# A change to a kernel

A Trainium2 kernel in raw Bass. Each change is traced through the code before it is run; then its result is given, and at the end why.

## The inputs

From the reference program:

~~~python
D_MODEL = 1024
BATCH = 1
SEQ = 512
DEPTH = 1
HEAD_DIM = 64
DIL_GROUPS = ((128, 1), (512, 4), (2048, 16))
DIL_HEADS_PER_GROUP = 4
N_DIL_HEADS = DIL_HEADS_PER_GROUP * len(DIL_GROUPS)
N_SB_HEADS = 8
DIL_WIDTH = N_DIL_HEADS * HEAD_DIM
DIL_OUT_WIDTH = DIL_HEADS_PER_GROUP * HEAD_DIM
SB_WIDTH = N_SB_HEADS * HEAD_DIM
D_FF = 4 * D_MODEL
BLOCK = 128
RMS_EPS = 1e-6
NEG_INF = -1e30
IN_COLS = 3 * DIL_WIDTH + 3 * SB_WIDTH + 2 * D_MODEL
SPLITS = (DIL_WIDTH, 2 * DIL_WIDTH, 3 * DIL_WIDTH,
          3 * DIL_WIDTH + SB_WIDTH, 3 * DIL_WIDTH + 2 * SB_WIDTH, 3 * DIL_WIDTH + 3 * SB_WIDTH,
          3 * DIL_WIDTH + 3 * SB_WIDTH + D_MODEL)
CHUNK = 64
N_META = 16
EPS = 1e-6
POOL_WIDTH = 512
POOL_GROUPS = 4
POOL_GROUP_DIM = POOL_WIDTH // POOL_GROUPS
POOL_WINDOWS = (2, 4, 8, 16)
GLA_HEADS = 4
GLA_DK = 64
GLA_DV = 128
GLA_KEY = GLA_HEADS * GLA_DK
GLA_VAL = GLA_HEADS * GLA_DV
GLA_GATE_RANK = 16
GLA_TAU = 16.0
D_FF_2 = 4 * D_MODEL
def setup_inputs(seed=0):
    out = dict(first_inputs(seed))
    for name, value in second_inputs(seed + 1).items():
        if name != "x":
            out[name + "_2"] = value
    return out
def setup_inputs(seed=0):
    import zlib
    import numpy as np
    out = dict(_drawn_inputs(seed))
    spreads = {}
    factors = {'norm_mix_g': 4.122,
     'b_gate': 8.0,
     'b_gate_2': 3.797,
     'gla_norm_2': 4.107,
     'norm_mlp_g': 4.287}
    for name, (base, spread) in spreads.items():
        noise = np.random.default_rng([zlib.crc32(name.encode()), seed]).standard_normal(out[name].shape)
        drawn = base * np.exp(spread * noise) if base else spread * noise
        out[name] = __import__('jax').numpy.asarray(drawn.astype(out[name].dtype))
    for name, factor in factors.items():
        out[name] = (out[name] * factor).astype(out[name].dtype)
    return out
~~~

## The kernel

This version passes the check below. Parts that the changes do not touch are left out, as marked.

~~~python
from contextlib import ExitStack
import concourse.bass as bass
from concourse import mybir
F32 = mybir.dt.float32
F32R = mybir.dt.float32r
I32 = mybir.dt.int32
BF16 = mybir.dt.bfloat16
U32 = mybir.dt.uint32
ALU = mybir.AluOpType
ACT = mybir.ActivationFunctionType
AX_X = mybir.AxisListType.X
P = 128
DM = 1024
KT = DM // P
S1 = 512
# ... lines 16 to 21 left out
D_FF = 4 * DM
CHUNKS = D_FF // DM
NEG = -1.0e30
EPS = 1.0e-6
HB = 256
B11, T1, T2_, T3, T4, B21, B22 = range(7)
# ... lines 28 to 55 left out
def make_loads():
# ... lines 57 to 68 left out
    wide("w_in", 3 * DIL_W + 3 * SB_W + DM, 8)
# ... lines 70 to 74 left out
    for c in range(CHUNKS):
        wide("mlp_in", c * DM, 8)
# ... lines 77 to 89 left out
    wide("w_in_2", 2064 + DM, 8)
# ... lines 91 to 94 left out
    for c in range(CHUNKS):
        wide("mlp_in_2", c * DM, 8)
# ... lines 97 to 129 left out
def build(nc, d):
# ... lines 131 to 133 left out
    for p, (_, _, kt, n, t) in enumerate(loads):
        for i in range(n):
            slab[t + i] = (p, i, kt, n)
    def weight_view(name, at, kt, cols):
        if name == "pool_mix":
            return d["w_pool_mix_2"][0].rearrange("g c e -> c g e")
        if name in ("mlp_out", "mlp_out_2"):
            c, i = at
            w = d["w_mlp_out" if name == "mlp_out" else "w_ff2_2"][0]
            return w[c * DM:(c + 1) * DM, i * 256:(i + 1) * 256].rearrange("(k p) n -> p k n", p=P)
# ... lines 144 to 148 left out
    with ctx:
        def sb(name, shape, dt=F32):
            return ctx.enter_context(nc.sbuf_tensor(name, shape, dt))
        def sem(name):
            return ctx.enter_context(nc.semaphore(name))
# ... lines 154 to 156 left out
        raw = sb("raw", [P, 2, 2 * DM])
        wh, wl = sb("wh", [P, 2, DM], F32R), sb("wl", [P, 2, DM], F32R)
# ... lines 159 to 171 left out
        with nc.sbuf_tensor("arena", [P, AR], F32) as arena:
            pass
        with ExitStack() as inner:
            Hl = inner.enter_context(nc.sbuf_tensor("Hl", [P, 4, 7 * HB], F32R))
            Sh = inner.enter_context(nc.sbuf_tensor("Sh", [P, 3 * S1], F32R))
            Sl = inner.enter_context(nc.sbuf_tensor("Sl", [P, 3 * S1], F32R))
            zf = inner.enter_context(nc.sbuf_tensor("zf", [P, 2048 + 3072 + 2304 + 1280], F32))
        W2h, W2l = sb("W2h", [P, KT, DM], F32R), sb("W2l", [P, KT, DM], F32R)
        late = sb("late", [P, 3 * DM])
        ps = ctx.enter_context(nc.psum_tensor("ps", [P, 8, 512], F32))
# ... lines 182 to 204 left out
        Vs = [SQ[:, :, :].rearrange("p a b -> p (a b)")[:, 0:DM].rearrange("p (c x) -> p c x", c=4),
              F[:, :, :].rearrange("p a b -> p (a b)")[:, 0:DM].rearrange("p (c x) -> p c x", c=4)]
# ... lines 207 to 241 left out
        raw2, g_row = late[:, 0:2 * DM], late[:, 2 * DM:3 * DM]
# ... lines 243 to 250 left out
        w_landed = [sem("w_landed0"), sem("w_landed1")]
# ... lines 252 to 255 left out
        hi_ready, lo_ready = sem("hi_ready"), sem("lo_ready")
        slab_done, evac_done = sem("slab_done"), sem("evac_done")
# ... lines 258 to 287 left out
            sem("gu_psum"), sem("u_ready"), sem("u_abs"), sem("u_exp"), sem("u_ln"), sem("la_ready"),
            sem("bs_ready"), sem("ebe_ready"))
        vr_psum, vr_copied = sem("vr_psum"), sem("vr_copied")
        d_ready, d_abs, d_exp, qk_ready, mm_done, sc_done = (
            sem("d_ready"), sem("d_abs"), sem("d_exp"), sem("qk_ready"), sem("mm_done"), sem("sc_done"))
        kn_psum, kn_copied, kv_psum, st_done = sem("kn_psum"), sem("kn_copied"), sem("kv_psum"), sem("st_done")
        o_step, o_sq, o_ms, o_sqrt, o_rstd, o_copied, o_turned = (
            sem("o_step"), sem("o_sq"), sem("o_ms"), sem("o_sqrt"), sem("o_rstd"), sem("o_copied"),
            sem("o_turned"))
        win_done = sem("win_done")
# ... lines 298 to 305 stand in the diff
            sem("hid_sq"), sem("t_diff"), sem("t4_diff"), sem("hid_hi"), sem("hid_lo"))
        w2_landed, w2_slot, w2_hi, w2_lo, g_landed = (
            sem("w2_landed"), sem("w2_slot"), sem("w2_hi"), sem("w2_lo"), sem("g_landed"))
        y_sq, y_low, y_eps_ready, y_ms, y_sqrt, y_rstd = (
            sem("y_sq"), sem("y_low"), sem("y_eps_ready"), sem("y_ms"), sem("y_sqrt"), sem("y_rstd"))
        y_left, y_right, out_done = sem("y_left"), sem("y_right"), sem("out_done")
        def dense_psum(t, kind):
            if kind == ONE:
                return ps[:, t % 2, :]
            bank = 2 * ((t + 1) % 2)
# ... lines 316 to 324 left out
            return ap.rearrange("p (a b) -> p a b", a=2) if kind == ALL else ap
        def flat(bank):
            return ps[:, bank:bank + 2, :].rearrange("p a b -> p (a b)")
        def width(kind):
            return S2 if kind == ALL else S1
        def raw_half(p_slot, half, kt, n):
            return raw[:, p_slot, 0:kt * n * P].rearrange("p (k n) -> p k n", k=kt)[
                :, :, half * P:(half + 1) * P]
        T_TOK = T2_MLP + 16 * (CHUNKS - 1) + 8
        W2_AT = {2: (0,), 3: (1,), 5: (2,), 6: (3, 4), 7: (5,)}
# ... lines 335 to 348 stand in the diff
            buf = AA if which == ONE else BB
            return buf[:, :, :, :].rearrange("p a k n -> p (a k n)")[:, 0:4 * 7 * HB].rearrange("p (k n) -> p k n", k=4)
        def hidden_part(t, k, b, n=1):
            return t[:, k, b * HB:(b + n) * HB]
        def so_far(which, per_chunk):
            return per_chunk * (CHUNKS - 1) if which == REAL else 0
        def quarter(p, o, kappa):
            return raw[:, p % 2, :].rearrange("p (k n) -> p k n", k=KT)[:, 4 * kappa:4 * kappa + 4, o * P:(o + 1) * P]
        def lower_pair(p):
# ... lines 358 to 360 left out
        def blk(ap):
            return ap.rearrange("p (k n) -> p k n", k=4)
        def pair_banks(q):
            base = 4 * (q % 2)
            return base + 2, base, base + 3, base + 1
# ... lines 366 to 379 left out
        def lr_slab(col):
            return w_slab(wh, T2_LR % 2, KT)[:, :, col:col + 16]
# ... lines 382 to 419 left out
        MLPS = {ONE: (T_MLP, N_HID, first_mlp), REAL: (T2_MLP, N2_HID, second_mlp)}
        block = ctx.enter_context(nc.Block())
        @block.sync
        def _(sp):
# ... lines 424 to 445 left out
            def mlp_loads(which, w1, w2):
                t0, _, p0 = MLPS[which]
                with sp.Fori(0, CHUNKS - 1) as c:
                    for i in range(8):
                        sp.wait_ge(lo_ready, t0 + 16 * c + 2 * i - 2)
                        if i < 4:
                            src = w1[:, bass.ds(c * DM + i * 256, 256)]
                        else:
                            src = w2[bass.ds(c * DM, DM), (i - 4) * 256:(i - 3) * 256]
# ... lines 455 to 477 left out
            def load_w2(i, landed):
                w2 = d["w_ff2_2"][0][(CHUNKS - 1) * DM:CHUNKS * DM, i * 256:(i + 1) * 256]
# ... lines 480 to 484 left out
            sp.dma_start(g_row, d["norm_final_2"].rearrange("(o n) -> o n", o=1).to_broadcast([P, DM]))\
# ... lines 486 to 500 left out
        def _(pool):
# ... lines 502 to 511 left out
            def convert_first(q, done):
                pool.wait_ge(w_first[q], 16)
                pool.tensor_copy(first_weights(wh, q), first_raw(q)).then_inc(done, 1)
# ... lines 515 to 540 left out
            def strassen_sums(which):
                t0, _, p0 = MLPS[which]
                pool.memset(mids, 0.0).then_inc(mids_zero, 1)
# ... lines 544 to 551 left out
                pool.tensor_tensor(x[:, :, 0, 1], x[:, :, 0, 1], mids[:, :, 0:HB], ALU.add).then_inc(x_combined, 1)
                pool.tensor_tensor(x[:, :, 1, 0], x[:, :, 1, 0], mids[:, :, 0:HB], ALU.subtract).then_inc(x_combined, 1)
                pool.tensor_tensor(x[:, :, 1, 1], x[:, :, 1, 1], mids[:, :, 0:HB], ALU.subtract).then_inc(x_combined, 1)
                pool.wait_ge(x_combined, n + 3)
                pool.tensor_tensor(x[:, :, 1, 1], x[:, :, 1, 1], mids[:, :, HB:2 * HB], ALU.subtract).then_inc(x_combined, 1)
                pool.wait_ge(x_combined, n + 4)
            def s13_sums(which, c, q):
                w = d["w_mlp_out" if which == ONE else "w_ff2_2"][0]
                u = so_far(which, 4) + 4 * c + q
                S3, S1_ = third(q), first(q)
                rows, cols = w[c * DM:(c + 1) * DM, :], slice(q * 256, (q + 1) * 256)
                right = slice(q * 256 + P, (q + 1) * 256)
# ... lines 564 to 570 stand in the diff
                pool.wait_ge(s13_base, 32 * u + 32)
                for kappa, s in ((0, S3), (1, S1_)):
                    pool.dma_start(blk(sums[:, s]), rows[kappa * S1:(kappa + 1) * S1, right]
                                   .rearrange("(k p) n -> p k n", p=P), accum_op=ALU.add).then_inc(s13_sum[q % 2], 16)
            after(pool.memset(masks[:, :, :], 1.0))
            for i, b in enumerate((32, 16, 8, 4, 2, 1)):
                for h in range(2):
                    v = masks[64 * h:64 * h + 64, i, :].rearrange("p (a b) -> p a b", b=b)
                    after(pool.affine_select(out=v, in_=v, compare_op=ALU.is_ge, fill=0.0, base=0,
                                             pattern=[[-b, CH // b], [0, b]], channel_multiplier=1))
# ... lines 581 to 618 left out
            done = 0
            for g in range(4):
# ... lines 621 to 626 left out
                for k in range(g + 1):
# ... lines 628 to 632 left out
                    done += 1
                    pool.wait_ge(win_done, done)
# ... lines 635 to 638 left out
        def _(act):
            act.dma_start(grow[0:KT, :], d["norm_mix_g"][0].rearrange("(a b) -> a b", b=P)).then_inc(gain_in, 16)
            def convert(t):
# ... lines 642 to 646 left out
                if t >= 2:
                    act.wait_ge(slab_done, t - 1)
                if t == T2_LR:
                    act.activation(lr_slab(0), raw_slab(t)[:, :, 0:16], ACT.Copy).then_inc(hi_ready, 1)
                else:
                    act.activation(w_slab(wh, t % 2, kt), raw_slab(t), ACT.Copy).then_inc(hi_ready, 1)
            def split(n, dst, src):
                act.wait_ge(f_ready, staged(n))
                act.activation(dst, src, ACT.Copy).then_inc(hi_split, 1)
# ... lines 656 to 661 left out
            def feed(norm, n, m, col, kind, dst=None, ready=None):
                if ready is not None:
                    ready()
                if m == KT - 1:
                    square(norm, m, kind)
                act.activation((Ah if dst is None else dst)[:, m, 0:width(kind)], X[:, m, S2 - width(kind):S2],
                               ACT.Copy, scale=vecT[:, col + m:col + m + 1]).then_inc(hi_split, 1)
# ... lines 669 to 677 left out
            def strassen_chunk(which, c):
                t0, _, p0 = MLPS[which]
                Hh, t = hidden_high(which), t0 + 16 * c
                squares, diffs, fourths = (so_far(which, n) + n * c for n in (8, 8, 4))
                pairs, blocks = so_far(which, 4) + 4 * c, so_far(which, 24) + 24 * c
                def slab_weights(j):
                    i = j // 2
                    if j % 2 == 0:
                        act.wait_ge(w_landed[(p0 + i) % 2], landed_count(p0, i) + 64 * c)
                    act.activation(w_slab(wh, j % 2, KT), raw_half((p0 + i) % 2, j % 2, KT, 2), ACT.Copy)\
                       .then_inc(hi_ready, 1)
# ... lines 689 to 703 stand in the diff
                    k = j % 4
                    f = first_half(k)[:, 0:3:2] if j < 4 else second_half[:, 3:5]
                    if j < 6:
                        act.wait_ge(slab_done, t + j + 1)
# ... lines 708 to 713 stand in the diff
                    if j < 4:
                        act.activation(hidden_part(Hh, k, B11, 2), first_half(k)[:, 0:2].rearrange("p b n -> p (b n)"),
                                       ACT.Copy).then_inc(hid_hi, 1)
# ... lines 717 to 731 stand in the diff
                for q in range(4):
                    done = blocks + 6 * q
# ... lines 734 to 745 stand in the diff
                        act.wait_ge(blk_done, done + 4)
                        act.wait_ge(w_landed[p0 % 2], landed_count(p0, 8) + 64 * c)
                        act.activation(w_slab(wh, 0, KT), raw_half(p0 % 2, 0, KT, 2), ACT.Copy).then_inc(hi_ready, 1)
                        act.wait_ge(slab_done, t + 16)
                        act.activation(w_slab(wh, 1, KT), raw_half(p0 % 2, 1, KT, 2), ACT.Copy).then_inc(hi_ready, 1)
            def mlp_last():
                t0, n0, w = T_MLP + 16 * (CHUNKS - 1), N_HID, width(ONE)
                for j in range(16):
                    t = t0 + j
                    if j < 7:
                        convert(t + 2)
                    if j < 8:
                        split(n0 + j, Ah[:, j, 0:w], F[:, (n0 + j) % 2, 0:w])
                    else:
# ... lines 760 to 769 left out
                        act.activation(Bh[:, m, META:S2], x, ACT.Copy, scale=gain2[:, m:m + 1])\
                           .then_inc(hi_split, 1)
                        if m == 0:
                            act.activation(Bh[:, :, 0:META], meta2, ACT.Copy).then_inc(meta_hi, 1)
# ... lines 774 to 782 left out
            def w2_high(i):
# ... lines 784 to 787 left out
                act.activation(w2_slab(W2h, i), raw2_half(i), ACT.Copy).then_inc(w2_hi, 1)
            def mlp_tokens():
                for j in range(8):
# ... lines 791 to 794 left out
                    act.activation(Bh[:, j, 0:S1], F[:, (N2_HID + j) % 2, 0:S1], ACT.Copy).then_inc(hi_split, 1)
                    for i in W2_AT.get(j, ()):
                        w2_high(i)
                for g in range(8):
                    a, t = g % 4, T_TOK + g
                    act.wait_ge(slab_done, t + 1)
# ... lines 801 to 806 left out
                    if g >= 4:
# ... lines 808 to 811 left out
                        act.activation(out_tile(a)[:, 0:S1], out_tile(a)[:, 0:S1], ACT.Copy, scale=r).then_inc(y_left, 1)
            act.preload_act_table(ACT.Sqrt)
            act.wait_ge(gain_ready, 1)
            def x_copy(m):
                act.wait_ge(act_ready, N_MIX + m + 1)
                act.activation(X[:, m, META:S2], ps[:, X_BANKS[m % 6], :], ACT.Copy).then_inc(xt_copied_act, 1)
            def x_hi(m):
                act.wait_ge(xt_psum, m + 1)
                act.activation(Ah[:, m, 0:S1], ps[:, X_BANKS[m % 6], :], ACT.Copy,
# ... lines 821 to 834 left out
            for a in range(4):
# ... lines 836 to 841 left out
                act.activation(SQ[:, :, :].rearrange("p a b -> p (a b)")[:, 0:DM], xnat[:, a, :], ACT.Square,
# ... lines 843 to 845 left out
            def v_copy(i, dst):
                act.wait_ge(vtrans_done, i + 1)
                act.activation(dst, ps[:, 6 + i % 2, :].rearrange("p (a b) -> p a b", a=4), ACT.Copy)\
                   .then_inc(vnat_copied, 1)
            for t in range(T_QKV_A + 3, T_GATE_A):
                convert(t + 1)
                if t == T_QKV_A + 9:
                    act.wait_ge(vec_ready, 1)
                    act.activation(halfb[:, :], vecT[:, B_GATE:B_GATE + 16], ACT.Copy, scale=0.5)\
# ... lines 855 to 861 left out
            def dil_exp(u):
                _, jp, _, w, c1 = dil_unit(u)
# ... lines 864 to 870 left out
            def dil_copy(u):
                n, _, _, _, c1 = dil_unit(u)
# ... lines 873 to 876 left out
                act.activation(PT[:, :, 0:ncol], ps[:, 4:6, 0:ncol], ACT.Copy).then_inc(pt_copied, 1)
            def dil_scale(u):
                _, jp, _, w, c1 = dil_unit(u)
                ncol = c1 + 2 * w
                act.wait_ge(rden_done, u + 1)
                for b in range(2):
                    x = 2 * u + b
                    act.activation(Lg[u % 2][:, b, 0:ncol], Lg[u % 2][:, b, 0:ncol], ACT.Copy,
                                   scale=stat[:, 3, x:x + 1]).then_inc(p_norm, 1)
            def oa_hi_copy(k):
                act.wait_ge(pv_done, 2 * k + 2)
                act.activation(oa_view(Bh, 3 - k), oT_view(k), ACT.Copy).then_inc(oa_hi, 1)
# ... lines 889 to 918 left out
            def sb_copy(w):
# ... lines 920 to 923 left out
                act.activation(PTb[:, :, 0:nk], ps[:, 4:6, 0:nk], ACT.Copy).then_inc(sb_pt_copied, 1)
            def ob_hi_copy(k):
                n = 3 - k
                act.wait_ge(sb_pv, 4 * k + 4)
                act.activation(Bh[:, 2:6, n * P:(n + 1) * P],
                               ps[:, ob_bank(n), :].rearrange("p (a b) -> p a b", a=4), ACT.Copy).then_inc(ob_hi, 1)
# ... lines 930 to 971 left out
            def job(what):
# ... lines 973 to 975 left out
                elif kind == "v_rows":
                    h = what[1]
                    act.wait_ge(vr_psum, h + 1)
                    act.activation(Vn[:, 0:4, h * P:(h + 1) * P],
                                   ps[:, 6 + h % 2, :].rearrange("p (m d) -> p m d", m=4), ACT.Copy)\
                       .then_inc(vr_copied, 1)
                    if h == 3:
                        act.wait_ge(vr_psum, 5)
                        act.activation(Vn[0:CH, 4, :], ps[0:CH, 6, :], ACT.Copy).then_inc(vr_copied, 1)
# ... lines 985 to 999 left out
                elif kind == "unit_mm":
                    y = what[1]
                    if U_END <= y < U_START:
                        j = y - U_END
                        act.wait_ge(kn_psum, j + 1)
                        act.activation(Kn[:, j, :], ps[:, 6 + j, :], ACT.Copy).then_inc(kn_copied, 1)
# ... lines 1006 to 1027 left out
            def evac(t):
# ... lines 1029 to 1042 left out
                elif T2_GO <= t < T2_OUT:
                    n = N2_M + t - T2_GO
                    if t == T2_GO:
                        act.wait_ge(slab_done, T2_GO)
# ... lines 1047 to 1066 left out
        def _(dve):
            def convert(t):
# ... lines 1069 to 1072 left out
                if t == T2_LR:
                    dve.tensor_tensor(lr_slab(16), raw_slab(t)[:, :, 0:16], lr_slab(0), ALU.subtract)\
                       .then_inc(lo_ready, 1)
                else:
                    dve.tensor_tensor(w_slab(wl, t % 2, kt), raw_slab(t), w_slab(wh, t % 2, kt), ALU.subtract)\
                       .then_inc(lo_ready, 1)
            def split(n, lo, src, hi):
                dve.wait_ge(hi_split, n + 1)
                dve.tensor_tensor(lo, src, hi, ALU.subtract).then_inc(act_ready, 1)
# ... lines 1082 to 1087 left out
            def feed(norm, n, m, col, kind, hi=None, lo=None):
# ... lines 1089 to 1093 left out
                dve.scalar_tensor_tensor(out=lo[:, m, 0:w], in0=X[:, m, S2 - w:S2], scalar=vecT[:, col + m:col + m + 1],
                                         in1=hi[:, m, 0:w], op0=ALU.mult, op1=ALU.subtract).then_inc(act_ready, 1)
            def stats(norm):
                dve.wait_ge(stat_done, norm + 1)
                dve.tensor_scalar(RS[:, 0:S1], ps[:, 7, :], 1.0 / DM, EPS, ALU.mult, ALU.add).then_inc(ms_ready, 1)
# ... lines 1099 to 1101 left out
            def scaled(t, dst, kind, rows=P):
                scale = RS[0:rows, META:S2] if kind == REAL else RS[0:rows, 0:width(kind)]
                dve.wait_ge(slab_done, t + 1)
                dve.tensor_tensor(tokens(dst, kind), dense_psum(t, kind)[0:rows], tokens(scale, kind), ALU.mult)\
                   .then_inc(evac_done, 1)
            def gated(t, no, g, dst, kind):
                dve.wait_ge(slab_done, t + 1)
# ... lines 1109 to 1111 left out
            def add_half(t, m, kind):
                dve.wait_ge(slab_done, t + 1)
# ... lines 1114 to 1116 left out
            def add_residual(t, ps_t, m, kind):
                dve.wait_ge(slab_done, t + 1)
                dve.tensor_tensor(X[:, m, META:S2], X[:, m, META:S2], dense_psum(ps_t, kind), ALU.add)\
                   .then_inc(evac_done, 1)
            def strassen_chunk(which, c):
                t0, _, p0 = MLPS[which]
                Hh, t = hidden_high(which), t0 + 16 * c
                squares, parts = so_far(which, 8) + 8 * c, so_far(which, 12) + 12 * c
                pairs, blocks = so_far(which, 4) + 4 * c, so_far(which, 24) + 24 * c
                reads = so_far(which, 8) + 8 * c
                def slab_weights(p, slot, count):
                    dve.wait_ge(hi_ready, count)
                    dve.tensor_tensor(w_slab(wl, slot, KT), raw_half(p % 2, slot, KT, 2), w_slab(wh, slot, KT),
                                      ALU.subtract).then_inc(lo_ready, 1)
# ... lines 1131 to 1137 stand in the diff
                def fourth_sum(q):
                    if q > 0:
                        dve.wait_ge(s4_lo, pairs + q)
                    dve.wait_ge(s2_sum, pairs + q + 1)
                    dve.tensor_tensor(blk(sums[:, S4]), quarter(p0 + 4 + q, 0, 1), blk(sums[:, S2_]), ALU.add)                       .then_inc(s4_sum, 1)
                def upper_left(q):
# ... lines 1144 to 1165 stand in the diff
                    dve.wait_ge(slab_done, t + j + 1)
                    if 0 < j < 4:
                        dve.wait_ge(hid_lo, parts + j)
                    if j >= 5:
                        dve.wait_ge(hid_lo, parts + 4 + 2 * k)
                    dve.scalar_tensor_tensor(out=f, in0=halves(dense_psum(t0 + j, which)), scalar=0.0,
                                             in1=halves(RS[:, 0:S1]), op0=ALU.max, op1=ALU.mult).then_inc(evac_done, 1)
                    if j < 6:
                        slab_weights(p0 + (j + 2) // 2, j % 2, t + j + 3)
# ... lines 1175 to 1187 stand in the diff
                    else:
                        h = second_half
                        dve.scalar_tensor_tensor(out=h[:, 0], in0=h[:, 4], scalar=-1.0, in1=first_half(k)[:, 1],
                                                 op0=ALU.mult, op1=ALU.subtract)
                        dve.tensor_tensor(h[:, 1], h[:, 4], first_half(k)[:, 2], ALU.subtract).then_inc(t_diff, 1)
                        dve.wait_ge(t_diff, squares + j + 1)
                        dve.scalar_tensor_tensor(out=h[:, 2], in0=h[:, 0], scalar=-1.0, in1=h[:, 3],
                                                 op0=ALU.mult, op1=ALU.subtract).then_inc(t4_diff, 1)
                        if j == 6:
                            upper_left(0)
# ... lines 1198 to 1210 stand in the diff
                    g1, g2, g3, g4 = pair_banks(q)
# ... lines 1212 to 1219 stand in the diff
                    dve.wait_ge(blk_done, done + 4)
                    dve.wait_ge(mid_read, reads + 2 * q + 1)
                    dve.tensor_tensor(mid, mid, ps[:, g2:g4 + 1, 0:HB], ALU.add).then_inc(mid_read, 1)
                    if last:
# ... lines 1224 to 1235 stand in the diff
                        slab_weights(p0, 1, t + 18)
                    else:
                        lower(q + 1)
            def mlp_last():
                t0, n0, w = T_MLP + 16 * (CHUNKS - 1), N_HID, width(ONE)
                for j in range(16):
                    t = t0 + j
                    if j < 7:
                        convert(t + 2)
                    if j < 8:
                        f = F[:, (n0 + j) % 2, 0:w]
                        dve.wait_ge(slab_done, t + 1)
# ... lines 1248 to 1252 left out
                    else:
# ... lines 1254 to 1265 left out
                        dve.scalar_tensor_tensor(out=Bl[:, m, META:S2], in0=X[:, m, META:S2],
                                                 scalar=gain2[:, m:m + 1], in1=Bh[:, m, META:S2],
                                                 op0=ALU.mult, op1=ALU.subtract).then_inc(act_ready, 1)
                        if m == 0:
                            dve.wait_ge(meta_hi, 1)
                            dve.tensor_tensor(Bl[:, :, 0:META], meta2, Bh[:, :, 0:META], ALU.subtract)\
# ... lines 1272 to 1282 left out
            def w2_low(i):
# ... lines 1284 to 1286 left out
                dve.tensor_tensor(w2_slab(W2l, i), raw2_half(i), w2_slab(W2h, i), ALU.subtract).then_inc(w2_lo, 1)
            def mlp_tokens():
                for j in range(8):
# ... lines 1290 to 1293 left out
                    dve.wait_ge(slab_done, t + 1)
# ... lines 1295 to 1299 left out
                    dve.tensor_tensor(Bl[:, j, 0:S1], f, Bh[:, j, 0:S1], ALU.subtract).then_inc(act_ready, 1)
# ... lines 1301 to 1303 left out
                for g in range(8):
                    a, t = g % 4, T_TOK + g
                    if g < 4:
# ... lines 1307 to 1309 left out
                        dve.tensor_scalar(y_eps[:, a:a + 1], y_sum[:, a:a + 1], 1.0 / DM, EPS, ALU.mult, ALU.add)\
# ... lines 1311 to 1313 left out
                    else:
# ... lines 1315 to 1317 left out
                        dve.tensor_scalar(r, y_sum[:, g:g + 1], 1.0 / DM, y_eps[:, a:a + 1], ALU.mult, ALU.add)\
# ... lines 1319 to 1322 left out
                        dve.scalar_tensor_tensor(out=out_tile(a)[:, S1:DM], in0=dense_psum(t, REAL), scalar=r,
                                                 in1=g_row[:, S1:DM], op0=ALU.mult, op1=ALU.mult).then_inc(y_right, 1)
# ... lines 1325 to 1359 left out
            def x_lo(m):
                dve.wait_ge(hi_split, N_MIX + m + 1)
                dve.scalar_tensor_tensor(out=Al[:, m, 0:S1], in0=ps[:, X_BANKS[m % 6], :],
                                         scalar=vecT[:, G_MIX + m:G_MIX + m + 1], in1=Ah[:, m, 0:S1],
                                         op0=ALU.mult, op1=ALU.subtract).then_inc(act_ready, 1)
            def convert_first(q, landed, n, done):
                dve.wait_ge(landed, n)
                dve.tensor_tensor(first_weights(wl, q), first_raw(q), first_weights(wh, q), ALU.subtract)\
                   .then_inc(done, 1)
# ... lines 1369 to 1393 left out
            for t in (0, 1):
                dve.wait_ge(slab_done, t + 1)
# ... lines 1396 to 1398 left out
            dve.tensor_scalar(r_x, stat[:, 4, 4:8], 1.0 / DM, EPS, ALU.mult, ALU.add).then_inc(ms_ready, 1)
# ... lines 1400 to 1411 left out
            for t in range(T_QKV_A + 3, T_GATE_A + 1):
                dve.wait_ge(slab_done, t)
# ... lines 1414 to 1443 left out
            def oa_lo(k):
                dve.wait_ge(oa_hi, k + 1)
                dve.tensor_tensor(oa_view(Bl, 3 - k), oT_view(k), oa_view(Bh, 3 - k), ALU.subtract)\
# ... lines 1447 to 1484 left out
            def ob_lo(k):
                n = 3 - k
                dve.wait_ge(ob_hi, k + 1)
                dve.tensor_tensor(Bl[:, 2:6, n * P:(n + 1) * P],
                                  ps[:, ob_bank(n), :].rearrange("p (a b) -> p a b", a=4),
                                  Bh[:, 2:6, n * P:(n + 1) * P], ALU.subtract).then_inc(ob_ready, 1)
# ... lines 1491 to 1527 left out
            def first_stats():
                dve.wait_ge(stat_done, 3)
                dve.tensor_scalar(RS1, ps[:, 7, :], 1.0 / DM, EPS, ALU.mult, ALU.add).then_inc(ms1_step, 1)
# ... lines 1531 to 1533 left out
                dve.scalar_tensor_tensor(out=RS[:, META:S2], in0=ps[:, 6, :], scalar=1.0 / DM, in1=RS[:, META:S2],
                                         op0=ALU.mult, op1=ALU.add)
                dve.tensor_scalar(RS[:, 0:META], ps[:, 5, 0:META], 1.0 / DM, EPS, ALU.mult, ALU.add)\
# ... lines 1537 to 1555 left out
            def evac(t):
# ... lines 1557 to 1560 left out
                elif t < T2_A:
                    dve.wait_ge(slab_done, t + 1)
# ... lines 1563 to 1571 left out
                elif t == T2_PM:
                    dve.wait_ge(slab_done, t + 1)
# ... lines 1574 to 1609 left out
            def job(what):
# ... lines 1611 to 1616 left out
                elif kind == "decay":
                    for j in range(2):
                        dve.wait_ge(u_ln, j + 1)
                        dve.scalar_tensor_tensor(out=la[:, j, PAD:PADL], in0=UU[:, j, :], scalar=0.0, in1=E2,
                                                 op0=ALU.min, op1=ALU.subtract).then_inc(la_ready, 1)
# ... lines 1622 to 1625 left out
                elif kind == "unit_d":
# ... lines 1627 to 1633 left out
                    dve.tensor_tensor(Ed[:, x % 2, :].rearrange("p (a b) -> p a b", b=b), v, ref, ALU.subtract)\
# ... lines 1635 to 1718 left out
                elif kind == "pool_split":
# ... lines 1720 to 1724 left out
                    dve.scalar_tensor_tensor(out=f, in0=wsum[:, g % 2, META:S2], scalar=1.0 / w,
                                             in1=apad[:, g, META:], op0=ALU.mult, op1=ALU.subtract)\
# ... lines 1727 to 1762 left out
        def _(pe):
            def products(t_ps, slot, kt, Oh, Ol, o0, kind, k_from, k_to, ready=None, col0=0):
                h, l = w_slab(wh, slot, kt), w_slab(wl, slot, kt)
                last = None
                for k in range(k_from, k_to):
                    if ready is not None:
                        ready(k)
# ... lines 1770 to 1784 left out
            def full_slab(t, Oh, Ol, o0, kind, ready=None, col0=0):
                kt = slab[t][2]
                slab_start(t)
                products(t, t % 2, kt, Oh, Ol, o0, kind, 0, kt, ready, col0).then_inc(slab_done, 1)
# ... lines 1789 to 1795 left out
                pe.matmul(ps[:, 7, :], ones[:, :], SS[:, 0:S1], start=True, stop=True).then_inc(stat_done, 1)
            def slab_with_stats(t, ops, kind, ready, sums):
                slab_start(t)
                products(t, t % 2, KT, *ops, 0, kind, 0, KT // 2, ready)
                sums()
                products(t, t % 2, KT, *ops, 0, kind, KT // 2, KT, ready).then_inc(slab_done, 1)
            def strassen_chunk(which, c):
                t0, t = MLPS[which][0], MLPS[which][0] + 16 * c
                Hh = hidden_high(which)
                pairs, parts = so_far(which, 4) + 4 * c, so_far(which, 12) + 12 * c
# ... lines 1806 to 1813 stand in the diff
                            ready(k)
                        for i, (w, x) in enumerate(((a[0], Hh), (a[0], Hl), (a[1], Hh))):
                            mm = pe.matmul(ps[:, bank, 0:HB], w[:, k, :], hidden_part(x, k, b),
                                           start=(first and k == 0 and i == 0), stop=(k == 3 and i == 2),
                                           skip_group_check=True)
                    return mm
                for j in range(1, 8):
                    pe.wait_ge(lo_ready, t + j + 1)
                    pe.wait_ge(evac_done, t + j - 1)
                    products(t0 + j, j % 2, KT, *NORMED[which], 0, which, 0, KT).then_inc(slab_done, 1)
                for q in range(4):
                    g1, g2, g3, g4 = pair_banks(q)
                    pe.wait_ge(a11_lo, pairs + q + 1)
                    if q == 0:
                        pe.wait_ge(hid_lo, parts + 4)
                        pe.wait_ge(evac_done, t + 7)
# ... lines 1830 to 1850 stand in the diff
                    block_product(A22_, T4, g4, False).then_inc(slab_done, 2)
                pe.wait_ge(lo_ready, t + 17)
                pe.wait_ge(evac_done, t + 14)
                products(t0, 0, KT, *NORMED[which], 0, which, 0, KT).then_inc(slab_done, 1)
            def mlp_last():
                t0 = T_MLP + 16 * (CHUNKS - 1)
                for j in range(1, 16):
                    ops = HIDDEN[ONE] if j >= 8 else NORMED[ONE]
                    full_slab(t0 + j, *ops, 0, ONE, split_ready(N_HID) if j == 8 else None)
            def mlp_tokens():
# ... lines 1861 to 1864 left out
                for g in range(8):
# ... lines 1866 to 1879 left out
                    mm.then_inc(slab_done, 1)
# ... lines 1881 to 1909 left out
            def warm(n):
                for _ in range(n):
# ... lines 1912 to 1916 left out
            def first_product(t, k, w, x, first=False, last=False):
                return pe.matmul(dense_psum(t, ONE), w_slab(w, t, KT)[:, k, :], x[:, k, 0:S1], start=first, stop=last)
            def first_hh(k):
# ... lines 1920 to 1924 left out
                for t in range(2):
                    first_product(t, k, wh, Ah, first=(k == 0))
            def first_lh(k):
                pe.wait_ge(act_ready, N_MIX + k + 1)
                for t in range(2):
                    first_product(t, k, wh, Al)
            def first_hl(k):
# ... lines 1932 to 1935 left out
                for t in range(2):
                    first_product(t, k, wl, Ah)
# ... lines 1938 to 1958 left out
            for t in range(2):
                for k in range(4, KT):
# ... lines 1961 to 1963 left out
                    first_product(t, k, wh, Ah)
                    first_product(t, k, wh, Al)
                    mm = first_product(t, k, wl, Ah, last=(k == KT - 1))
                mm.then_inc(slab_done, 1)
# ... lines 1968 to 2110 left out
            for i in range(SB_STEPS):
                if i < 16:
# ... lines 2113 to 2116 left out
                    if i % 2:
                        mm.then_inc(slab_done, 1)
# ... lines 2119 to 2248 left out
            for t in range(T2, T2_OUT):
                if t == T2_PM:
                    slab_start(t)
                    pe.wait_ge(vr_copied, 5)
                    h, l = w_slab(wh, t % 2, 4), w_slab(wl, t % 2, 4)
# ... lines 2254 to 2257 left out
                    mm.then_inc(slab_done, 1)
# ... lines 2259 to 2262 left out
                elif t == T2_LR:
                    slab_start(t)
                    for k in range(KT):
                        for b in (Bh, Bl):
                            for half in range(2):
                                mm = pe.matmul(dense_psum(t, ALL)[:, half, :], w_slab(wh, t % 2, KT)[:, k, :],
                                               b[:, k, half * HALF2:(half + 1) * HALF2],
                                               start=k == 0 and b is Bh, stop=k == KT - 1 and b is Bl)
                    mm.then_inc(slab_done, 1)
# ... lines 2272 to 2285 left out
def kernel(**inputs):
# ... lines 2287 to 2295 left out
    aps["out"] = nc.dram_tensor("out_0", (1, S1, DM), F32, kind="ExternalOutput").ap()
# ... lines 2297 to 2299 left out
~~~

## The check

Each version is built for the chip and then run in the instruction-level simulator with its race detector on. The run must end, and the outputs must be finite and agree with the reference within bounds. A version can fail by a data race, a semaphore race, a deadlock, NaN or inf, wrong values, a read of memory that it has not written, or a refusal by the build. The simulator fills memory that was never written with NaN and refuses most reads of bytes that still belong to an earlier tile. The race detector takes semaphore waits and drains, with what follows from them, as order. Queue order serves between TensorE's matmuls and transposes, except in the row-tile case below; on another engine it does not order a compute instruction's write after an earlier compute instruction's read, whatever the distance. It also counts as data races, when nothing orders them, two engines on one PSUM bank and 32-partition quadrant, reads included; two matmuls from different row tiles of one tiling mode into one bank and quadrant; and two Pool instructions in which different Q7 cores both read or both write the same 16 partitions, the cores being counted from each operand's start partition. A wait on an engine's compute instruction covers its earlier compute instructions. Most reads of SBUF or PSUM bytes last written under another tensor's name are refused, padding included.

## Change 1, to the kernel above

~~~diff
--- before.py
+++ after.py
@@ -298,8 +298,8 @@
         silu_tanh, silu_done = sem("silu_tanh"), sem("silu_done")
         blk_done, mid_read, mids_zero, x_combined = (
             sem("blk_done"), sem("mid_read"), sem("mids_zero"), sem("x_combined"))
-        a11_hi, a11_lo, s1_hi, s1_lo = sem("a11_hi"), sem("a11_lo"), sem("s1_hi"), sem("s1_lo")
-        s23_hi, s23_lo, s4_hi, s4_lo = sem("s23_hi"), sem("s23_lo"), sem("s4_hi"), sem("s4_lo")
+        a11_hi, a11_lo, s13_hi, s13_lo = sem("a11_hi"), sem("a11_lo"), sem("s13_hi"), sem("s13_lo")
+        s2_hi, s2_lo, s4_hi, s4_lo = sem("s2_hi"), sem("s2_lo"), sem("s4_hi"), sem("s4_lo")
         s13_base, s2_sum, s4_sum = sem("s13_base"), sem("s2_sum"), sem("s4_sum")
         s13_sum = sem("s13_sum0"), sem("s13_sum1")
         hid_sq, t_diff, t4_diff, hid_hi, hid_lo = (
@@ -335,14 +335,14 @@
         W2_AT_OUT = {1: 6, 2: 7}
         mids = zf[:, 0:2048].rearrange("p (q n) -> p q n", q=4)
         sums = zf[:, 2048:5120].rearrange("p (s n) -> p s n", s=6)
-        S2_, S4 = 4, 5
+        S4, S2_ = 4, 5
         second_half = zf[:, 7424:8704].rearrange("p (b n) -> p b n", b=5)
         def third(q):
             return 2 * (q % 2)
         def first(q):
             return 2 * (q % 2) + 1
-        def third_and_second(q):
-            return sums[:, third(q):S2_ + 1:S2_ - third(q)]
+        def first_and_third(q):
+            return sums[:, third(q):first(q) + 1].rearrange("p s n -> p (s n)")
         def first_half(k):
             return zf[:, 5120 + (3 - k) * 512:5120 + (3 - k) * 512 + 768].rearrange("p (b n) -> p b n", b=3)
         def hidden_high(which):
@@ -564,7 +564,7 @@
                 if c == 0 and q == 0:
                     pool.wait_ge(slab_done, MLPS[which][0] + 1)
                 if u > 1:
-                    pool.wait_ge(s23_lo, u - 1)
+                    pool.wait_ge(s4_lo, u - 1)
                 for o, s in ((0, S3), (1, S1_)):
                     at = slice(q * 256 + o * P, q * 256 + o * P + P)
                     pool.dma_start(blk(sums[:, s]), rows[0:S1, at].rearrange("(k p) n -> p k n", p=P))                        .then_inc(s13_base, 16)
@@ -689,15 +689,19 @@
                 def upper_left(q):
                     act.wait_ge(w_landed[(p0 + 4 + q) % 2], landed_count(p0, 4 + q) + 64 * c)
                     act.activation(blk(Sh[:, 0:S1]), quarter(p0 + 4 + q, 0, 0), ACT.Copy).then_inc(a11_hi, 1)
-                def first_sum(q):
+                def first_sums(q):
                     act.wait_ge(s13_sum[q % 2], 16 * pairs + 32 * (q // 2) + 32)
-                    act.activation(Sh[:, S1:2 * S1], sums[:, first(q)], ACT.Copy).then_inc(s1_hi, 1)
-                def middle_sums(q):
+                    act.activation(Sh[:, S1:3 * S1], first_and_third(q), ACT.Copy).then_inc(s13_hi, 1)
+                def second_sum(q):
                     act.wait_ge(s2_sum, pairs + q + 1)
-                    act.activation(wh[:, 0, :].rearrange("p (s n) -> p s n", s=2), third_and_second(q), ACT.Copy)                       .then_inc(s23_hi, 1)
+                    act.activation(wh[:, 0, S1:DM], sums[:, S2_], ACT.Copy).then_inc(s2_hi, 1)
                 def fourth_sum(q):
                     act.wait_ge(s4_sum, pairs + q + 1)
-                    act.activation(Sh[:, 2 * S1:3 * S1], sums[:, S4], ACT.Copy).then_inc(s4_hi, 1)
+                    act.activation(wh[:, 0, 0:S1], sums[:, S4], ACT.Copy).then_inc(s4_hi, 1)
+                def last_sums(q):
+                    act.wait_ge(s4_sum, pairs + q + 1)
+                    act.activation(wh[:, 0, :], sums[:, S4:S2_ + 1].rearrange("p s n -> p (s n)"), ACT.Copy)\
+                       .then_inc(s4_hi, 1)
                 def lower(q):
                     act.activation(lower_slot(wh), lower_pair(p0 + 4 + q), ACT.Copy).then_inc(hi_ready, 2)
                 for j in range(8):
@@ -708,6 +712,9 @@
                         slab_weights(j + 2)
                     if j == 5:
                         upper_left(0)
+                    if j == 7:
+                        act.wait_ge(slab_done, t + 7)
+                        second_sum(0)
                     act.wait_ge(evac_done, t + j + 1)
                     act.activation(f, f, ACT.Square).then_inc(hid_sq, 1)
                     act.wait_ge(t_diff, diffs + j + 1)
@@ -717,15 +724,13 @@
                     else:
                         act.activation(hidden_part(Hh, k, T2_, 2), second_half[:, 0:2].rearrange("p b n -> p (b n)"),
                                        ACT.Copy).then_inc(hid_hi, 1)
-                        if j == 6:
+                        if j == 7:
                             fourth_sum(0)
                         act.wait_ge(t4_diff, fourths + k + 1)
                         act.activation(hidden_part(Hh, k, T4, 3), second_half[:, 2:5].rearrange("p b n -> p (b n)"),
                                        ACT.Copy).then_inc(hid_hi, 1)
                     if j == 2:
-                        first_sum(0)
-                    if j == 6:
-                        middle_sums(0)
+                        first_sums(0)
                     if j == 7:
                         act.wait_ge(slab_done, t + j + 1)
                         lower(0)
@@ -734,12 +739,10 @@
                     if q < 3:
                         act.wait_ge(blk_done, done + 1)
                         upper_left(q + 1)
-                        act.wait_ge(blk_done, done + 2)
-                        first_sum(q + 1)
                         act.wait_ge(blk_done, done + 4)
-                        middle_sums(q + 1)
+                        first_sums(q + 1)
                         act.wait_ge(blk_done, done + 5)
-                        fourth_sum(q + 1)
+                        last_sums(q + 1)
                         act.wait_ge(slab_done, t + 8 + 2 * q + 2)
                         lower(q + 1)
                     else:
@@ -1131,7 +1134,7 @@
                 def second_sum(q):
                     p = p0 + 4 + q
                     if q > 0:
-                        dve.wait_ge(s23_lo, pairs + q)
+                        dve.wait_ge(s4_lo, pairs + q)
                     dve.wait_ge(w_landed[p % 2], landed_count(p0, 4 + q) + 64 * c)
                     dve.wait_ge(s13_sum[q % 2], 16 * pairs + 32 * (q // 2) + 32)
                     dve.tensor_tensor(blk(sums[:, S2_]), blk(sums[:, first(q)]), quarter(p, 0, 0), ALU.add)                       .then_inc(s2_sum, 1)
@@ -1144,22 +1147,31 @@
                     dve.wait_ge(a11_hi, pairs + q + 1)
                     dve.tensor_tensor(blk(Sl[:, 0:S1]), quarter(p0 + 4 + q, 0, 0), blk(Sh[:, 0:S1]),
                                       ALU.subtract).then_inc(a11_lo, 1)
-                def first_sum(q):
-                    dve.wait_ge(s1_hi, pairs + q + 1)
-                    dve.tensor_tensor(Sl[:, S1:2 * S1], sums[:, first(q)], Sh[:, S1:2 * S1], ALU.subtract).then_inc(s1_lo, 1)
-                def middle_sums(q):
-                    dve.wait_ge(s23_hi, pairs + q + 1)
-                    dve.tensor_tensor(wl[:, 0, :].rearrange("p (s n) -> p s n", s=2), third_and_second(q),
-                                      wh[:, 0, :].rearrange("p (s n) -> p s n", s=2), ALU.subtract).then_inc(s23_lo, 1)
+                def first_sums(q):
+                    dve.wait_ge(s13_hi, pairs + q + 1)
+                    dve.tensor_tensor(Sl[:, S1:3 * S1], first_and_third(q), Sh[:, S1:3 * S1], ALU.subtract)\
+                       .then_inc(s13_lo, 1)
+                def second_low(q):
+                    dve.wait_ge(s2_hi, so_far(which, 1) + c + 1)
+                    dve.tensor_tensor(wl[:, 0, S1:DM], sums[:, S2_], wh[:, 0, S1:DM], ALU.subtract).then_inc(s2_lo, 1)
                 def fourth_low(q):
                     dve.wait_ge(s4_hi, pairs + q + 1)
-                    dve.tensor_tensor(Sl[:, 2 * S1:3 * S1], sums[:, S4], Sh[:, 2 * S1:3 * S1], ALU.subtract)                       .then_inc(s4_lo, 1)
+                    dve.tensor_tensor(wl[:, 0, 0:S1], sums[:, S4], wh[:, 0, 0:S1], ALU.subtract).then_inc(s4_lo, 1)
+                def last_low(q):
+                    dve.wait_ge(s4_hi, pairs + q + 1)
+                    dve.tensor_tensor(wl[:, 0, :], sums[:, S4:S2_ + 1].rearrange("p s n -> p (s n)"), wh[:, 0, :],
+                                      ALU.subtract).then_inc(s4_lo, 1)
                 def lower(q):
                     dve.wait_ge(hi_ready, t + 8 + 2 * q + 2)
                     dve.tensor_tensor(lower_slot(wl), lower_pair(p0 + 4 + q), lower_slot(wh), ALU.subtract)\
                        .then_inc(lo_ready, 2)
                 def halves(ap):
                     return ap.rearrange("p (t n) -> p t n", t=2)
+                def first_mids(q):
+                    g1, _, g3, _ = pair_banks(q)
+                    dve.wait_ge(blk_done, blocks + 6 * q + 2)
+                    dve.tensor_tensor(halves(mids[:, q]), halves(mids[:, q]), ps[:, g1:g3 + 1, 0:HB], ALU.add)\
+                       .then_inc(mid_read, 1)
                 for j in range(8):
                     k = j % 4
                     f = first_half(k)[:, 0:3:2] if j < 4 else second_half[:, 3:5]
@@ -1175,13 +1187,13 @@
                     if j == 6:
                         fourth_sum(0)
                     if j == 7:
-                        middle_sums(0)
+                        second_low(0)
                     dve.wait_ge(hid_sq, squares + j + 1)
                     if j < 4:
                         h = first_half(k)
                         dve.tensor_tensor(h[:, 1], h[:, 0], h[:, 2], ALU.subtract).then_inc(t_diff, 1)
                         if j == 3:
-                            first_sum(0)
+                            first_sums(0)
                         dve.wait_ge(hid_hi, parts + j + 1)
                         dve.tensor_tensor(hidden_part(Hl, k, B11, 2), h[:, 0:2].rearrange("p b n -> p (b n)"),
                                           hidden_part(Hh, k, B11, 2), ALU.subtract).then_inc(hid_lo, 1)
@@ -1198,13 +1210,14 @@
                         dve.wait_ge(hid_hi, parts + 4 + 2 * k + 1)
                         dve.tensor_tensor(hidden_part(Hl, k, T2_, 2), h[:, 0:2].rearrange("p b n -> p (b n)"),
                                           hidden_part(Hh, k, T2_, 2), ALU.subtract).then_inc(hid_lo, 1)
+                        if j == 7:
+                            fourth_low(0)
+                            first_mids(0)
                         dve.wait_ge(hid_hi, parts + 4 + 2 * k + 2)
                         dve.tensor_tensor(hidden_part(Hl, k, T4, 3), h[:, 2:5].rearrange("p b n -> p (b n)"),
                                           hidden_part(Hh, k, T4, 3), ALU.subtract).then_inc(hid_lo, 1)
                     if j == 5:
                         second_sum(0)
-                    if j == 6:
-                        fourth_low(0)
                     if j == 7:
                         lower(0)
                 for q in range(4):
@@ -1212,8 +1225,8 @@
                     done, last = blocks + 6 * q, q == 3
                     x0, x1 = X[:, 2 * q, META:S2], X[:, 2 * q + 1, META:META + HB]
                     mid = halves(mids[:, q])
-                    dve.wait_ge(blk_done, done + 2)
-                    dve.tensor_tensor(mid, mid, ps[:, g1:g3 + 1, 0:HB], ALU.add).then_inc(mid_read, 1)
+                    if q > 0:
+                        first_mids(q)
                     if not last:
                         second_sum(q + 1)
                         fourth_sum(q + 1)
@@ -1224,12 +1237,11 @@
                         slab_weights(p0, 0, t + 17)
                     else:
                         upper_left(q + 1)
-                        first_sum(q + 1)
-                        middle_sums(q + 1)
+                        first_sums(q + 1)
                     dve.wait_ge(blk_done, done + 6)
                     dve.tensor_tensor(halves(x0), halves(x0), ps[:, g1:g3 + 1, 0:HB], ALU.add)
                     if not last:
-                        fourth_low(q + 1)
+                        last_low(q + 1)
                     dve.wait_ge(slab_done, t + 8 + 2 * q + 2)
                     dve.tensor_tensor(x1, x1, ps[:, g4, 0:HB], ALU.subtract).then_inc(evac_done, 2)
                     if last:
@@ -1806,8 +1818,8 @@
                 reads = so_far(which, 8) + 8 * c
                 upper, lower = slice(0, S1), slice(S1, DM)
                 A12_, A22_ = (blk(wh[:, 1, upper]), blk(wl[:, 1, upper])), (blk(wh[:, 1, lower]), blk(wl[:, 1, lower]))
-                S3_, S2_ = (blk(wh[:, 0, upper]), blk(wl[:, 0, upper])), (blk(wh[:, 0, lower]), blk(wl[:, 0, lower]))
-                A11_, S1_, S4_ = ((blk(Sh[:, i * S1:(i + 1) * S1]), blk(Sl[:, i * S1:(i + 1) * S1])) for i in range(3))
+                S4_, S2_ = (blk(wh[:, 0, upper]), blk(wl[:, 0, upper])), (blk(wh[:, 0, lower]), blk(wl[:, 0, lower]))
+                A11_, S3_, S1_ = ((blk(Sh[:, i * S1:(i + 1) * S1]), blk(Sl[:, i * S1:(i + 1) * S1])) for i in range(3))
                 def block_product(a, b, bank, first, ready=None):
                     for k in range(4):
                         if ready is not None:
@@ -1830,21 +1842,23 @@
                     else:
                         pe.wait_ge(evac_done, t + 8 + (2 * (q - 1) if q >= 2 else 0))
                     block_product(A11_, B11, g1, True).then_inc(blk_done, 1)
-                    pe.wait_ge(s1_lo, pairs + q + 1)
+                    pe.wait_ge(s13_lo, pairs + q + 1)
                     block_product(S1_, T1, g3, True).then_inc(blk_done, 1)
-                    pe.wait_ge(s23_lo, pairs + q + 1)
-                    ready = None
+                    ready, all_ready = None, None
                     if q == 0:
+                        pe.wait_ge(s2_lo, so_far(which, 1) + c + 1)
                         pe.wait_ge(evac_done, t + 8)
                         def ready(k):
                             pe.wait_ge(hid_lo, parts + 4 + 2 * k + 1)
+                        def all_ready(k):
+                            pe.wait_ge(hid_lo, parts + 4 + 2 * k + 2)
+                    else:
+                        pe.wait_ge(s4_lo, pairs + q + 1)
                     block_product(S2_, T2_, g2, True, ready).then_inc(blk_done, 1)
                     block_product(S3_, T3, g4, True).then_inc(blk_done, 1)
-                    if q == 0:
-                        pe.wait_ge(hid_lo, parts + 12)
                     pe.wait_ge(s4_lo, pairs + q + 1)
                     pe.wait_ge(mid_read, reads + 2 * q + 1)
-                    block_product(S4_, B22, g3, False).then_inc(blk_done, 1)
+                    block_product(S4_, B22, g3, False, all_ready).then_inc(blk_done, 1)
                     pe.wait_ge(lo_ready, t + 8 + 2 * q + 2)
                     block_product(A12_, B21, g1, False).then_inc(blk_done, 1)
                     pe.wait_ge(mid_read, reads + 2 * q + 2)
~~~

### Trace

1. Hunks in order.
- Semaphores: s1/s23 pairs become s13_hi/lo and s2_hi/lo; s4_hi/lo stay.
- `S4, S2_ = 4, 5` swaps the two slots of `sums`; `first_and_third` gives two adjacent slots (third, first).
- Pool `s13_sums`: gate becomes `s4_lo >= u - 1`.
- ACT helpers: S3,S1 go to Sh[S1:3*S1]; S2 to wh[:,0,S1:DM]; S4 to wh[:,0,0:S1]; `last_sums` does both for q>0.
- ACT j loop: `slab_done >= t+7` and `second_sum(0)` at j=7, `fourth_sum(0)` moved to j=7, `first_sums(0)` at j=2.
- ACT q loop: `first_sums` after blk 4, `last_sums` after blk 5, for q<3 only.
- DVE `second_sum` gate on s4_lo; low halves rearranged likewise; `first_mids` helper.
- DVE j loop: `second_low(0)`, `fourth_low(0)`, `first_mids(0)` at j=7, `first_sums(0)` at j=3.
- DVE q loop: `first_mids` for q>0, `last_low` after blk 6.
- PE: names S4_/S2_ on slot 0 of wh/wl, A11_/S3_/S1_ on Sh/Sl; waits changed, `all_ready` per k.

2. Layout. third(0), first(0) = 0, 1 and third(1), first(1) = 2, 3, so `first_and_third` yields S3 then S1, 1024 columns into Sh[512:1536]. PE unpacks A11_, S3_, S1_ as thirds 0, 1, 2, which matches. `sums[:, 4:6]` is S4 then S2, into wh[:,0,0:512] and wh[:,0,512:1024]; PE has S4_ on upper and S2_ on lower. Values match. All operands are F32 or F32R in SBUF, except the mids PSUM operand, which existed before. ScalarE and VectorE may read these.

3. Can Pool overwrite a sums slot early? Unit u reuses unit u-2's slots after `pool.wait_ge(s4_lo, u - 1)`. Count u-1 is reached by unit u-2's fourth_low or last_low. On DVE that follows its `first_sums`, which waited on s13_hi, and its `second_sum`. For u=2 the count is 1; for u=12 (second MLP, so_far=12) it is 11. All readers are covered.

4. Is sums[S2_] overwritten early by `second_sum(q+1)`? It waits `s4_lo, pairs + q + 1`. For q=0, fourth_low(0) follows second_low(0) on DVE, and that waited on s2_hi, so ACT has read it too. For q=1, last_low(1) waited on s4_hi, after ACT's combined read. Ordered.

5. j=7, chunk 0. ACT waits slab_done t+7, so slab 6, the last dense user of slot 0, is finished, and it writes wh[:,0,512:1024] once s2_sum reaches 1 (DVE, j=5). DVE at j=7 evacuates after slab_done t+8 and then waits s2_hi. ACT has issued that before waiting on evac_done t+8. No cycle. fourth_sum(0) needs s4_sum from DVE j=6, already issued, and fourth_low(0) then gets s4_hi.

6. Does `first_mids(0)` inside j=7 block something PE needs? It wants blk_done blocks+2. PE reaches that with a11_lo, hid_lo parts+4, evac_done t+7 and s13_lo, all produced before it: s13_lo at j=3, evac_done t+7 at j=6. The later Hl[T4..B22] parts are only awaited by `all_ready` at S4, which is after blk 4. No deadlock. Banks: q=0 gives 2, 0, 3, 1; the mids read takes 2 and 3 while PE writes 0 and 1, and S4 into bank 3 waits `mid_read, reads+1`. That bank is protected. The mids_zero wait is in none of the printed chunk lines; its place is left out.

7. T parts: S2 uses T2 with hid_lo parts+5,7,9,11; S3 uses T3, written by the same two-block instruction. S4 with B22 waits parts+6,8,10,12, and by k=3 everything is present for B21 and T4. Covered.

8. q loop, q=0..2. Order of products on PE: A11 (1), S1 (2), S2 (3), S3 (4), S4 (5), A12 (6), A22. `first_sums(q+1)` overwrites Sh[512:1536], read by products 2 and 4, after `blk_done, done + 4`. `last_sums(q+1)` overwrites all of wh[:,0,:], read by products 3 and 5, after `blk_done, done + 5`. DVE's writes follow s13_hi and s4_hi. PE's S2 at q+1 waits s4_lo pairs+q+2, supplied by last_low(q+1), which needs blk 5 and 6 of q only. Sound and live.

9. q=3, the branch that the diff leaves alone. Does slot 0 still become free at the same product? ACT runs `act.wait_ge(blk_done, done + 4)`, then `act.wait_ge(w_landed[p0 % 2], landed_count(p0, 8) + 64 * c)`, then `act.activation(w_slab(wh, 0, KT), raw_half(p0 % 2, 0, KT, 2), ACT.Copy)`. This is the same region the dense products read as slot 0, 8 x 128 = 1024 columns of wh[:,0,:]. Previously slot 0 held S3 and S2, dead after product 4, and S4 sat in Sh. Now `S4_` is `blk(wh[:, 0, upper])`, and product 5 is `block_product(S4_, B22, g3, False, all_ready)`, which reads it after blk_done done+4 has been incremented.

10. Does another wait put ACT after product 5? With c=0, done = blocks+18, so ACT waits blocks+22 while product 5 ends at blocks+23. The other wait is the next chunk's weight DMA, gated for i=0 by `lo_ready, t0 + 16*(c+1) - 2`, that is t+14. lower(2) on DVE brings lo_ready to t+14, and it is issued in the q=1 trip, before product 5 of q=3. The printed gate therefore supplies no order. ACT's preceding work at q=2 ends at `lower(3)` after slab_done t+14, again earlier. Nothing printed orders ACT's write of wh[:,0,0:512] after PE's twelve matmuls per product 5 reading it.

11. The low half has the same hole. DVE at q=3 waits blk_done done+4 and its own mid_read, adds mids, then `slab_weights(p0, 0, t + 17)`, which waits only on hi_ready t+17 from that ACT copy, and writes w_slab(wl, 0, KT). Its blk_done done+6 wait comes afterwards. PE reads wl[:,0,0:512] in product 5. PE also needs mid_read reads+7 for product 5, which is early, from first_mids(3); it gives PE no order before the ACT write either.

12. Forecast. The layout, counts and liveness hold. S4's move into slot 0 extended that slot's life to product 5, while the q=3 refill is still released at product 4. The unordered write against PE's reads exists in every Strassen chunk, on every schedule, since no wait joins them; corrupted S4 weights would be a consequence, but the race detector should report the pair first. The expected failure is a data race on wh (and wl) slot 0.

Verdict before the run: it fails with a data race (chance of passing: 4 in 100).

### Result

The version failed with a data race.

~~~text
RaceCondition: Single-core race (core 0)
WRITE(wh) without proper synchronization with prior op READ(wh) which is PE instruction #2572, but this WRITE is only synchronized with PE instructions through #2570.
Prior Instruction I-7411 :  PE Matmult out=[dt.float32@ps_set+3584:[[4096, 128], [1, 256]]] in=[dt.float32r@Hl_set+1536:[[7168, 128], [1, 256]], dt.float32r@wh_set:[[2048, 128], [1, 128]]] start_tensor_calc=False stop_tensor_calc=False tile_size=(128, 128) tile_position=(0, 0) 
Current Instruction I-1486 : ACT Activation wait:S[w_landed0]>=R[Activation_tmp_1483] out=[dt.float32r@wh_set:[[2048, 128], [1, 1024]]] in=[dt.float32@raw_set:[[4096, 128], [256, 8], [1, 128]], 0, 1, 0] func=ActivationFunctionType.Copy  update:S[hi_ready]++1
~~~

## Trying a fix

Steps 9 and 10 found this fault. The message's write is the q=3 refill `w_slab(wh, 0, KT)`, covering PE only through #2570; #2572 reads `wh` at offset 0 with an `Hl` operand, a matmul of `S4_`. With S4 kept in slot 0, a repair must order the refill after product 5.

~~~diff
--- before.py
+++ after.py
@@ -747,5 +747,5 @@
                         lower(q + 1)
                     else:
-                        act.wait_ge(blk_done, done + 4)
+                        act.wait_ge(blk_done, done + 5)
                         act.wait_ge(w_landed[p0 % 2], landed_count(p0, 8) + 64 * c)
                         act.activation(w_slab(wh, 0, KT), raw_half(p0 % 2, 0, KT, 2), ACT.Copy).then_inc(hi_ready, 1)
~~~

Count done + 5 arrives with the last matmul of product 5, the final reader of slot 0, so the refill of `wh` follows it. DVE's write of `wl` waits for `hi_ready` at t + 17, raised by that refill, and is ordered too. Product 5 needs only `s4_lo` and `mid_read` at reads + 7, both supplied earlier, so no cycle arises. A second race hidden behind this one, in a left-out line, is the remaining risk. Chance of passing: 90 in 100.

The patched version passed the check.

The patched version passed, so the run confirms that a release at `done + 5` orders the refill after product 5; it was not run on a chip. The patch cures the fault: S4 stays in slot 0, and no printed line needs the same mending. The wait suits the new layout and orders no more than that needs.

## Why change 1 failed

Before change 1, S4 sat in `Sh`, so the fourth product, `S3_`, was the last reader of slot 0 and a release at `done + 4` protected the refill. The deciding rule, that a write on one engine after a read on another must be ordered by semaphore waits or drains, or by what follows from them, comes from the check. The Trainium skill's architecture page calls unsynchronised concurrent access to the same memory a real hazard. A chip could thus multiply by next-chunk weights in place of S4 (not run).

The trace in hindsight. The forecast was right. Step 9 decided it, and steps 10 and 11 showed that no printed wait makes up for it.

Step 10, "PE's twelve matmuls per product 5 reading it": of the twelve, eight read `wh` (`a[0]` appears twice per k) and four read `wl`.

Step 8, "needs blk 5 and 6 of q only": `last_low` also waits `s4_hi`, which needs `s4_sum`, and DVE's `second_sum` before it waits `w_landed` and `s13_sum`.

Step 6 leaves the `mids_zero` wait to unprinted lines. Step 9 quotes `landed_count` without its definition, and step 10 takes that wait to be for the next chunk's weight DMA. The gate that step 10 quotes stands inside the `Fori` of `mlp_loads`; the load that follows the last Strassen chunk is in left-out lines, so "every Strassen chunk" in step 12 rests partly on those.

The failing result settles the `wh` pair. The `wl` race of step 11 follows from the code but is not named in the message; the patched version passes with neither. Its pass also supports the layout, counts and liveness of steps 2 to 8.

To carry over. When a change moves an operand into a shared buffer, find that operand's last reader and recheck every later overwrite of the buffer, including branches the diff leaves alone, such as the last-trip refill here.
